# A change to a kernel

A Trainium2 kernel in raw Bass for eight cores. Each change is traced through the code before it is run; then its result is given, and at the end why.

## The inputs

From the reference program:

~~~python
D_MODEL = 1024
BATCH = 4
SEQ = 4096
DEPTH = 2
DEC_BATCH = 32
DEC_SEQ = 32
PAST_LEN = 4096
CHUNK = 64
N_MIXERS = 2
N_ATTN_LAYERS = (DEPTH + 1) // 2
N_GMLP_LAYERS = DEPTH // 2
HEAD_DIM = 64
N_HEADS = D_MODEL // HEAD_DIM
N_KV_HEADS = 4
GQA_GROUP = N_HEADS // N_KV_HEADS
WINDOW = 128
WIN_CHUNKS = WINDOW // CHUNK
QKV_DIM = (N_HEADS + 2 * N_KV_HEADS) * HEAD_DIM
GMLP_CHUNK = 128
GMLP_HALF = 3 * D_MODEL
GMLP_GROUPS = 8
GMLP_GROUP_DIM = GMLP_HALF // GMLP_GROUPS
D_FF = 4 * D_MODEL
PLE_DIM = 256
EPS = 1e-6
NEG_INF = -1e30
kernel_name = 'hybrid_swa_sink_gmlp_stream_step'
def setup_inputs(seed: int = 0) -> dict:
    key = jax.random.key(seed)
    ks = jax.random.split(key, 24)
    f32 = jnp.float32
    nrm = lambda k, shape, scale: jax.random.normal(k, shape, f32) * scale
    win_rows = min(WINDOW, PAST_LEN)
    return {
        'x_prompt': nrm(ks[0], (BATCH, SEQ, D_MODEL), 1.0),
        'x_sample': nrm(ks[1], (DEC_BATCH, DEC_SEQ, D_MODEL), 1.0),
        'p_prompt': nrm(ks[2], (DEPTH, BATCH, SEQ, PLE_DIM), 1.0),
        'p_sample': nrm(ks[3], (DEPTH, DEC_BATCH, DEC_SEQ, PLE_DIM), 1.0),
        'cache_k': nrm(ks[4], (N_ATTN_LAYERS, DEC_BATCH, win_rows, N_KV_HEADS, HEAD_DIM), 1.0),
        'cache_v': nrm(ks[5], (N_ATTN_LAYERS, DEC_BATCH, win_rows, N_KV_HEADS, HEAD_DIM), 1.0),
        'g_mix': 1.0 + nrm(ks[6], (DEPTH, D_MODEL), 0.05),
        'g_ffn': 1.0 + nrm(ks[7], (DEPTH, D_MODEL), 0.05),
        'g_ple': 1.0 + nrm(ks[8], (DEPTH, D_MODEL), 0.05),
        'attn_w_qkv': nrm(ks[9], (N_ATTN_LAYERS, D_MODEL, QKV_DIM), D_MODEL ** -0.5),
        'attn_q_norm': 1.0 + nrm(ks[10], (N_ATTN_LAYERS, HEAD_DIM), 0.05),
        'attn_k_norm': 1.0 + nrm(ks[11], (N_ATTN_LAYERS, HEAD_DIM), 0.05),
        'attn_sinks': nrm(ks[12], (N_ATTN_LAYERS, N_HEADS), 1.0),
        'attn_w_o': nrm(ks[13], (N_ATTN_LAYERS, N_HEADS * HEAD_DIM, D_MODEL), (N_HEADS * HEAD_DIM) ** -0.5),
        'gmlp_w_uv': nrm(ks[14], (N_GMLP_LAYERS, D_MODEL, 2 * GMLP_HALF), D_MODEL ** -0.5),
        'gmlp_v_norm': 1.0 + nrm(ks[15], (N_GMLP_LAYERS, GMLP_HALF), 0.05),
        'gmlp_w_s': nrm(ks[16], (N_GMLP_LAYERS, GMLP_GROUPS, GMLP_CHUNK, GMLP_CHUNK), 0.5 * GMLP_CHUNK ** -0.5),
        'gmlp_b_s': 1.0 + nrm(ks[17], (N_GMLP_LAYERS, GMLP_GROUPS, GMLP_CHUNK), 0.02),
        'gmlp_w_out': nrm(ks[18], (N_GMLP_LAYERS, GMLP_HALF, D_MODEL), GMLP_HALF ** -0.5),
        'ffn_w1': nrm(ks[19], (DEPTH, D_MODEL, D_FF), D_MODEL ** -0.5),
        'ffn_w2': nrm(ks[20], (DEPTH, D_FF, D_MODEL), D_FF ** -0.5),
        'ple_w_proj': nrm(ks[21], (DEPTH, PLE_DIM, D_MODEL), PLE_DIM ** -0.5),
        'ple_w_gate': nrm(ks[22], (DEPTH, D_MODEL, D_MODEL), D_MODEL ** -0.5),
    }
~~~

## The kernel

This version passes the check below. Parts that the changes do not touch are left out, as marked.

~~~python
from contextlib import ExitStack
import numpy as np
import concourse.bass as bass
import concourse.mybir as mybir
from concourse.bass_utils import run_bass_kernel_spmd
F32 = mybir.dt.float32
BF16 = mybir.dt.bfloat16
AF = mybir.ActivationFunctionType
ALU = mybir.AluOpType
AX = mybir.AxisListType
EPS = 1e-6
N_HEADS = 16
SLOPES = [2.0 ** (-8.0 * (h + 1) / N_HEADS) for h in range(N_HEADS)]
NEG = -32768.0
NST = 2
TPS = 8
TP = TPS * 128
TMAX = TP + 128
NTOK = NST * TP + 128
NWB = 6
SLOT = 4096
AW = 73728 // 2
CN_G = 0
CN_QK = 48
CN_QS = 50
CN_SINK = 58
CN_VG = 74
CN_N = 98
GCOL = {"n0": 0, "nh": 0, "gn": 8, "fn0": 16, "fn1": 24, "pn0": 32, "pn1": 40}
def groups_of(st):
    return [(0, 512), (512, 512)] + ([(TP, 128)] if st == NST - 1 else [])
def tiles_of(t0, n):
    return range(t0 // 128, (t0 + n) // 128)
def norm_tail(st, ph, gi):
    out = [("rs", st, ph, gi)]
    if not ph.startswith("fn"):
        out += [("ap", st, ph, gi, c) for c in range(8)]
    return out
def merged(*parts):
    live = [[list(p), float(t), 0.0] for p, t in parts]
    out = []
    while live:
        s = min(live, key=lambda x: x[2] / x[1])
        if not s[0]:
            live.remove(s)
            continue
        steps, cost = s[0].pop(0)
        s[2] += cost
        out += steps
    return out
def flat(bundles):
    return [s for steps, _ in bundles for s in steps]
def qkv_bundles(st, gi, n, halo=False):
    out, wait = [], []
    chunks = [("kp", st, gi, p) for p in range(2)]
    tiles = [0] if halo else list(tiles_of(*groups_of(st)[gi]))
    cost = 8 * max(n, 128)
    for c in chunks:
        out.append(([c + (0,)] + wait + [c + (1,)], cost))
        wait = [("hb",) + c]
    for t in tiles:
        out.append(([("vp", st, gi, t)] + wait, 8 * 256))
        wait = []
    if not halo:
        for c in range(8):
            q = ("qp", st, gi, c)
            out.append(([q + (0,)] + wait + [q + (1,)], cost))
            wait = [("hb",) + q]
    out.append((wait, 0))
    return out
def rest_norm_bundles(st):
    out = []
    todo = ([("nh", "h")] if st == 0 else []) + [("n0", gi) for gi in range(1, len(groups_of(st)))]
    for ph, gi in todo:
        for c in range(8):
            out.append(([("sq", st, ph, gi, c)] + ([("nm", st, ph, gi, c - 1)] if c else []), 1024))
        out.append(([("nm", st, ph, gi, 7)] + norm_tail(st, ph, gi), 0))
    return out
def attn_bundles(st, tiles):
    units = [(t, g) for t in tiles for g in range(4)]
    out = []
    for i in range(len(units) + 3):
        if i < len(units):
            for half in range(2):
                out.append(([("sc", st) + units[i] + (half,)], 1024))
        if 2 <= i < len(units) + 2:
            out.append(([("pv", st) + units[i - 2]], 1024))
        if i >= 3 and units[i - 3][1] == 3:
            out.append(([("tr", st, units[i - 3][0])], 1024))
    return out
def sample_bundles(st):
    out = []
    for g in range(4):
        for kt in range(5):
            out.append(([("ss", st, g, kt)], 1024))
        out.append(([("spv", st, g)], 2560))
    out.append(([("tr", st, TPS)], 1024))
    return out
def wo_bundles(st, gi, n):
    out = []
    for dc in range(8):
        steps = [("wo", st, gi, dc), ("cp", st, "fn0", gi, dc), ("sq", st, "fn0", gi, dc)]
        if dc >= 2:
            steps.append(("nm", st, "fn0", gi, dc - 2))
        out.append((steps, 8 * max(n, 128)))
    out.append(([("nm", st, "fn0", gi, 6), ("nm", st, "fn0", gi, 7)] + norm_tail(st, "fn0", gi), 0))
    return out
def blocks8(kind, st, tag, ph, ng):
    seq = [(dc, gi) for dc in range(6) for gi in range(ng)] + [(dc, gi) for gi in range(ng) for dc in (6, 7)]
    out, wait = [], []
    for dc, gi in seq:
        out.append((kind, st) + tag + (dc, gi))
        out += wait
        if kind == "wx":
            out.append(("cp", st, ph, gi, dc))
        out.append(("sq", st, ph, gi, dc))
        wait = [("nm", st, ph, gi, dc)] + (norm_tail(st, ph, gi) if dc == 7 else [])
    return out, wait
def ffn_steps(st, l, wait):
    ng = len(groups_of(st))
    out = []
    for f in range(32):
        for gi in range(ng):
            out.append(("w1", st, l, f, gi))
            out += wait
            wait = []
    more, wait = blocks8("w2", st, (l,), "pn%d" % l, ng)
    return out + more, wait
def ple_bundles(st, l, gi, n, wait):
    out = []
    for dc in range(8):
        steps = [("pg", st, l, gi, dc)]
        if dc == 1 or (dc == 0 and n < 512):
            steps += wait
            wait = []
        if l == 0 and dc >= 1:
            steps.append(("sq", st, "gn", gi, dc - 1))
        if l == 0 and dc >= 2:
            steps.append(("nm", st, "gn", gi, dc - 2))
        out.append((steps, 10 * max(n, 128)))
    wait = []
    if l == 0:
        wait = [("sq", st, "gn", gi, 7), ("nm", st, "gn", gi, 6), ("nm", st, "gn", gi, 7)] + norm_tail(st, "gn", gi)
    return out, wait
def gmlp_steps(st, wait):
    grp = groups_of(st)
    ng = len(grp)
    out = []
    for gi in range(ng):
        for j in range(2):
            for i, t in enumerate(tiles_of(*grp[gi])):
                out.append(("vv", st, gi, j, t))
                if wait and i == 1:
                    out += wait
                    wait = []
    for j in range(2, 8):
        for gi in range(ng):
            out += [("vv", st, gi, j, t) for t in tiles_of(*grp[gi])]
    out += [("rv", st, gi) for gi in range(ng)]
    queue = []
    for g in range(8):
        for j in range(3):
            for gi in range(ng):
                out.append(("uu", st, g, j, gi))
                queue.append(("sp", st, g, j, gi))
                if len(queue) > 6:
                    out.append(queue.pop(0))
    out += queue
    more, wait = blocks8("wx", st, (), "fn1", ng)
    return out + more, wait
def stage_order(st):
    last = st == NST - 1
    grp = groups_of(st)
    ng = len(grp)
    out = [("begin", st)]
    if st == 0:
        for c in range(8):
            out += [("sq", 0, "n0", 0, c), ("nm", 0, "n0", 0, c)]
        out += norm_tail(0, "n0", 0)
    out += merged((qkv_bundles(st, 0, 512), 65536 + 8192), (rest_norm_bundles(st), 9500 * (ng - 1)))
    if st == 0:
        out += flat(qkv_bundles(0, "h", 128, halo=True))
    rest = [b for gi in range(1, ng) for b in qkv_bundles(st, gi, grp[gi][1])]
    out += merged((attn_bundles(st, range(0, 4)), 58000), (rest, 74000 * (1.25 if last else 1)))
    out += merged((attn_bundles(st, range(4, 8)), 58000), (wo_bundles(st, 0, 512), 33000))
    if not last:
        out.append(("halo", st))
        out += flat(wo_bundles(st, 1, 512))
    else:
        out += merged((sample_bundles(st), 31000), (wo_bundles(st, 1, 512), 33000))
        out += flat(wo_bundles(st, 2, 128))
    steps, wait = ffn_steps(st, 0, [])
    out += steps
    for gi in range(ng):
        bundles, wait = ple_bundles(st, 0, gi, grp[gi][1], wait)
        out += flat(bundles)
    steps, wait = gmlp_steps(st, wait)
    out += steps
    steps, wait = ffn_steps(st, 1, wait)
    out += steps
    for gi in range(ng):
        bundles, wait = ple_bundles(st, 1, gi, grp[gi][1], wait)
        if not last and gi == 1:
            pre = [([("sq", 1, "n0", 0, c)] + ([("nm", 1, "n0", 0, c - 1)] if c else []), 1500) for c in range(8)]
            pre.append(([("nm", 1, "n0", 0, 7)] + norm_tail(1, "n0", 0), 1500))
            out += merged((bundles, 41000), (pre, 24000))
        else:
            out += flat(bundles)
    return out
ORDER = [s for st in range(NST) for s in stage_order(st)]
class Count:
    def __init__(self):
        self.n = 0
        self.at = {}
    def mark(self, key):
        self.n += 1
        self.at[key] = self.n
    def __getitem__(self, key):
        return self.at[key]
WBLOCKS = []
for _st in range(NST):
    WBLOCKS += [("wkv", _st), ("wq0", _st), ("wq1", _st), ("wo0", _st), ("wo1", _st)]
    for _l in range(2):
        if _l == 1:
            WBLOCKS += [("v%d" % j, _st) for j in range(8)]
            WBLOCKS += [("u%d" % j, _st) for j in range(8)]
            WBLOCKS += [("x%d" % j, _st) for j in range(8)]
        WBLOCKS += [("a%d%d" % (_l, j), _st) for j in range(8)]
        WBLOCKS += [("b%d%d" % (_l, j), _st) for j in range(8)]
        WBLOCKS += [("p%d" % _l, _st), ("g%d0" % _l, _st), ("g%d1" % _l, _st)]
WIDX = {b: i for i, b in enumerate(WBLOCKS)}
def weights_of(s):
    k, st = s[0], s[1]
    if k in ("kp", "vp"):
        return ["wkv"]
    if k == "qp":
        return ["wq%d" % (s[3] // 4)]
    if k == "wo":
        return ["wo%d" % (s[3] // 4)]
    if k == "w1":
        return ["a%d%d" % (s[2], s[3] // 4)]
    if k == "w2":
        return ["b%d%d" % (s[2], s[3])]
    if k == "pg":
        return ["p%d" % s[2], "g%d%d" % (s[2], s[4] // 4)]
    if k == "vv":
        return ["v%d" % s[3]]
    if k == "uu":
        return ["u%d" % s[2]]
    if k == "wx":
        return ["x%d" % s[2]]
    return []
BANK = {}
FULL = {}
STAT = Count()
SQ = Count()
SQREL = {}
RS = Count()
AP = Count()
NA = Count()
RH = Count()
AD = Count()
ADREL = {}
HID = Count()
H = Count()
PU = {}
PUREL = {}
PR = Count()
US = Count()
SSQ = Count()
RVD = Count()
RVA = Count()
GN = Count()
VG = Count()
WLAST = {}
def tabulate():
    used = [0] * 8
    filled = [0] * 8
    ring = {}
    def take(key, banks, name=None):
        name = name or tuple(banks)
        i = ring.get(name, 0)
        ring[name] = i + 1
        b = banks[i % len(banks)]
        used[b] += 1
        BANK[key] = (b, used[b])
        if key[0] not in ("rs", "hb"):
            filled[b] += 1
            FULL[key] = filled[b]
    pool = None
    pu = 0
    holder = {}
    for s in ORDER:
        k, st = s[0], s[1]
        if k == "begin":
            pool = [0, 1, 2]
        elif k == "sq":
            SQ.mark(("nm",) + s[1:])
        elif k == "cp":
            NA.mark(s)
        elif k == "nm":
            if s[4] == 0:
                bank = 5 if s[2] == "nh" else 3 if s[2] == "fn0" else 3 + s[3]
                take(("rs",) + s[1:4], [bank])
            STAT.mark(s)
            SQREL[SQ[s]] = STAT.n
        elif k == "rs":
            RS.mark(s)
        elif k == "ap":
            AP.mark(s)
        elif k in ("kp", "qp"):
            if s[4] == 0:
                take(s[:4], pool)
            else:
                SQ.mark(("hb",) + s[:4])
# ... lines 316 to 322 left out
        elif k == "vp":
            take(s, pool)
        elif k == "sc":
            take(s, [4, 5])
# ... lines 327 to 334 left out
        elif k == "ss":
            if s[2] == 0 and s[3] == 0:
                pu = 0
            take(s, [4, 5])
# ... lines 339 to 342 left out
        elif k == "wo":
            take(s, pool)
        elif k == "w1":
            pool = [0, 1, 2, 6, 7]
            take(s, pool)
            AD.mark(s)
            HID.mark(s)
            ADREL[AD.n] = ("hid", s)
        elif k == "w2":
            take(s, pool)
            H.mark(s)
        elif k == "pg":
            take(s + ("p",), pool)
            take(s + ("g",), pool)
            AD.mark(s)
            H.mark(s)
            ADREL[AD.n] = ("h", s)
        elif k == "vv":
            take(s, pool)
            SSQ.mark(s)
        elif k == "rv":
# ... lines 364 to 371 left out
        elif k == "uu":
            take(s, pool)
            US.mark(s)
        elif k == "sp":
            take(s, pool)
            PR.mark(s)
        elif k == "wx":
            take(s, pool)
        job = {"pg": s + ("g",)}.get(k, s[:4] if k in ("kp", "qp") else s)
        for name in weights_of(s):
            WLAST[name, st] = job
tabulate()
UKEY = {n: s[1:] for s, n in US.at.items()}
def build_program():
    nc = bass.Bass("TRN2", target_bir_lowering=False)
    def din(name, shape):
        return nc.dram_tensor(name, list(shape), F32, kind="ExternalInput").ap()
    def dout(name, shape):
        return nc.dram_tensor(name, list(shape), F32, kind="ExternalOutput").ap()
# ... lines 391 to 401 left out
    bsd = din("bsd", [1024])
    cbias = din("cbias", [128, 9, 128])
    w_q = din("w_q", [2, 128, 8, 512])
    w_kv = din("w_kv", [128, 8, 512])
# ... lines 406 to 421 left out
    def sem(name):
        return es.enter_context(nc.semaphore(name))
    def sb(name, shape, dt):
        return es.enter_context(nc.sbuf_tensor(name, list(shape), dt))
    hT = sb("hT", [128, 8, TMAX], F32)
    nT = sb("nT", [128, 8, TMAX], BF16)
    pT = sb("pT", [128, 2, TMAX], BF16)
    sqr = [sb(f"sq{i}", [128, 512], BF16) for i in range(3)]
    adr = [sb(f"ad{i}", [128, 512], F32) for i in range(3)]
    tp = sb("tp", [128, 512], F32)
    tph = [tp[:, 256 * i:256 * i + 256].bitcast(BF16) for i in range(2)]
    rs_t = sb("rstd", [128, TMAX], F32)
    bias4 = sb("bias4", [128, 9, 128], BF16)
    WtT = sb("WtT", [128, 2, 8, 128], BF16)
    bbc = sb("bbc", [128, 1024], F32)
# ... lines 437 to 450 left out
    pb = [es.enter_context(nc.psum_tensor(f"pb{i}", [128, 512], F32)) for i in range(8)]
    def carve(lo, shape, dt):
        n = int(np.prod(shape))
        if dt == F32:
            ap = arena[:, lo // 2:lo // 2 + 2 * n].bitcast(F32)
            assert lo + 4 * n <= 2 * AW
        else:
            ap = arena[:, lo // 2:lo // 2 + n]
            assert lo + 2 * n <= 2 * AW
        if len(shape) == 2:
            ap = ap.rearrange("p (a b) -> p a b", a=shape[0])
        elif len(shape) == 3:
            ap = ap.rearrange("p (a b c) -> p a b c", a=shape[0], b=shape[1])
        return ap
    qT = carve(0, [8, TMAX], BF16)
    kz = carve(18432, [4, TMAX], BF16)
# ... lines 467 to 479 left out
    SLB = 9 * 384 * 2
# ... lines 481 to 509 left out
    kvi = sem("kv_cleared")
    wl = [sem(f"w_loaded{i}") for i in range(NWB)]
    xl = [[sem(f"x_loaded{gi}_{c}") for c in range(8)] for gi in range(3)]
    ys = [[sem(f"y_stored{gi}_{c}") for c in range(8)] for gi in range(2)]
    ys2 = sem("y_stored2")
    xpl = [sem(f"xp_loaded{c}") for c in range(8)]
    cnl = sem("cn_loaded")
    hhl = sem("halo_x_loaded")
    bl = sem("bias_loaded")
    pl = sem("p_loaded")
    wsl = sem("spatial_loaded")
# ... lines 521 to 524 left out
    N_INI = 9
    def span_all(st):
        return TP + (128 if st == NST - 1 else 0)
    P_LOADS = {(0, 0): 16, (0, 1): 32, (1, 0): 48, (1, 1): 64}
    def xcount(st, gi):
        return 16 * (st + 1) if gi < 2 else 16
    def wslot(name, st):
        i = WIDX[name, st]
        return i % NWB, 16 * (i // NWB + 1)
    def wview(name, st, a, b):
        return wring[WIDX[name, st] % NWB][:, 0:a * b].rearrange("p (c f) -> p c f", c=a)
    def hview(s, c):
        _, st, ph, gi = s[:4]
        t0, n = (0, 128) if gi == "h" else groups_of(st)[gi]
        if ph == "nh":
            return hTh[:, c, :]
        if ph == "n0" and st == 1 and gi == 0:
            return xp[:, c, :]
        return hT[:, c, t0:t0 + n]
    def rsview(ph, gi, t0, n):
        return rs_t[:, TP:TP + 128] if ph == "nh" else rs_t[:, t0:t0 + n]
    def span(st, gi):
        return (0, 128) if gi == "h" else groups_of(st)[gi]
    def kjob(st, t, g):
        if t < 0:
            return ("kp", 0, "h", g // 2)
        return ("kp", st, next(i for i, x in enumerate(groups_of(st)) if t in tiles_of(*x)), g // 2)
    def vjob(st, t):
        if t < 0:
            return ("vp", 0, "h", 0)
        return ("vp", st, next(i for i, x in enumerate(groups_of(st)) if t in tiles_of(*x)), t)
    def gi_of(st, t):
        return next(i for i, x in enumerate(groups_of(st)) if t in tiles_of(*x))
    def kv_of(st, t, g):
        if t < 0:
            return khal[:, g, :], vhal[:, g, :]
        return kz[:, g, t * 128:(t + 1) * 128], va[:, t, g, :]
    def pe_program():
        pe = nc.tensor
        seen = set()
        def first(key):
            new = key not in seen
            seen.add(key)
            return new
        def weights(name, st, a, b):
            if first((name, st)):
                slot, value = wslot(name, st)
                pe.wait_ge(wl[slot], value)
            return wview(name, st, a, b)
        def bank(job):
            b, n = BANK[job]
            if n > 1:
                pe.wait_ge(ev[b], n - 1)
            return pb[b], full[b]
        def evicted(job):
            if first(("evicted", job)):
                b, n = BANK[job]
                pe.wait_ge(ev[b], n)
        def normed(st, ph, gi, c):
            if first(("ap", st, ph, gi, c)):
                pe.wait_ge(aps, AP["ap", st, ph, gi, c])
        def copied(st, ph, gi, c):
            if first(("cp", st, ph, gi, c)):
                pe.wait_ge(nas, NA["cp", st, ph, gi, c])
        pe.wait_ge(inis, N_INI)
        for s in ORDER:
            k, st = s[0], s[1]
            if k == "nm":
                _, _, ph, gi, c = s
                n = span(st, gi)[1]
                b, use = BANK["rs", st, ph, gi]
                if c == 0 and use > 1:
                    pe.wait_ge(ev[b], use - 1)
                i = SQ[s]
                pe.wait_ge(sqs, i)
                pe.matmul(pb[b][:, 0:n], ones_d[:], sqr[(i - 1) % 3][:, 0:n], start=(c == 0), stop=(c == 7)).then_inc(stat, 1)
            elif k in ("kp", "qp"):
# ... lines 602 to 610 left out
                for kc in range(4 * half, 4 * half + 4):
                    normed(st, "nh" if gi == "h" else "n0", gi, kc)
                    x = nTh[:, kc, :] if gi == "h" else nT[:, kc, t0:t0 + n]
                    ins = pe.matmul(out[:, 0:n], w[:, kc, f0:f0 + 128], x, start=(kc == 0), stop=(kc == 7))
                if half:
                    ins.then_inc(done, 1)
            elif k == "hb":
# ... lines 618 to 620 left out
                pe.wait_ge(sqs, i)
                pe.matmul(out[:, 0:n], blk1[:], sqr[(i - 1) % 3][:, 0:n], start=True, stop=True).then_inc(stat, 1)
            elif k == "vp":
                _, _, gi, t = s
                w = weights("wkv", st, 8, 512)
                out, done = bank(s)
                for kc in range(8):
                    normed(st, "nh" if gi == "h" else "n0", gi, kc)
                    x = nTh[:, kc, :] if gi == "h" else nT[:, kc, t * 128:(t + 1) * 128]
                    ins = pe.matmul(out[:, 0:256], x, w[:, kc, 256:512], start=(kc == 0), stop=(kc == 7))
                ins.then_inc(done, 1)
            elif k == "sc":
                _, _, t, g, half = s
                if st == 0 and t == 0:
                    if first("bias"):
                        pe.wait_ge(bl, 16)
                if first(("kv", st)):
                    pe.wait_ge(kvi, 3 * (st + 1))
                if t == 0 and st == 1 and first("halo"):
                    pe.wait_ge(halos, 2)
                pbi = 2 if (st == 0 and t == 0) else 0
                out, done = bank(s)
                pe.matmul(out[:], identb[:], bias4[:, pbi:pbi + 2, :].rearrange("p a b -> p (a b)").unsqueeze(1).to_broadcast([128, 2, 256]), start=True, stop=False)
                for hl in range(2):
                    c = (g // 2) * 4 + 2 * half + hl
                    evicted(("qp", st, gi_of(st, t), c))
                    for kt in range(2):
                        if t - 1 + kt >= 0 or st == 0:
                            evicted(kjob(st, t - 1 + kt, g))
                        o = hl * 256 + kt * 128
                        ins = pe.matmul(out[:, o:o + 128], kv_of(st, t - 1 + kt, g)[0], qT[:, c, t * 128:(t + 1) * 128], start=False, stop=(hl == 1 and kt == 1))
                ins.then_inc(done, 1)
            elif k == "pv":
# ... lines 654 to 666 left out
            elif k == "ss":
# ... lines 668 to 675 left out
                bi = 5 + kt if kt < 4 else 4
                pe.matmul(out[:], identb[:], bias4[:, bi, :].unsqueeze(1).to_broadcast([128, 4, 128]), start=True, stop=False)
                for hh in range(4):
                    c = (g // 2) * 4 + hh
# ... lines 680 to 724 left out
            elif k == "w2":
# ... lines 726 to 729 left out
                for f in range(32):
                    if f in (0, 28, 29, 30, 31) and first(("hid", st, l, gi, f)):
                        pe.wait_ge(hids, HID["w1", st, l, f if f else 27, gi])
                    ins = pe.matmul(out[:, 0:n], w[:, f, :], hid[:, f, t0:t0 + n], start=(f == 0), stop=(f == 31))
# ... lines 734 to 766 left out
            elif k == "sp":
# ... lines 768 to 772 left out
                for i, t in enumerate(tiles_of(t0, n)):
                    if first(("gn", st, t)):
                        pe.wait_ge(gns, GN[st, t])
                    ins = pe.matmul(out[:, i * 128:(i + 1) * 128], gvn[g][:, t, j * 128:(j + 1) * 128], WtT[:, 1 if t == TPS else 0, g, :], start=True, stop=True)
                ins.then_inc(done, 1)
            elif k == "wx":
# ... lines 779 to 782 left out
                for f in range(24):
                    if f in (0, 21, 22, 23) and first(("prd", st, gi, f)):
                        j = f if f else 20
                        pe.wait_ge(prs, PR["sp", st, j // 3, j % 3, gi])
                    ins = pe.matmul(out[:, 0:n], w[:, f, :], prd[f // 3][:, f % 3, t0:t0 + n], start=(f == 0), stop=(f == 23))
                ins.then_inc(done, 1)
    def act_program():
        act = nc.scalar
        def square(key, src, n):
            i = SQ[key]
            if i > 3:
                act.wait_ge(stat, SQREL[i - 3])
            act.activation(sqr[(i - 1) % 3][:, 0:n], src, AF.Square).then_inc(sqs, 1)
        def ad_slot(key):
            i = AD[key]
            if i > 3:
                how, of = ADREL[i - 3]
                if how == "job":
                    b, n = BANK[of]
                    act.wait_ge(ev[b], n)
                elif how == "hid":
                    act.wait_ge(hids, HID[of])
                else:
                    act.wait_ge(hs, H[of])
            return adr[(i - 1) % 3]
# ... lines 808 to 810 left out
        for s in ORDER:
            k, st = s[0], s[1]
            if k == "sq":
                _, _, ph, gi, c = s
                t0, n = span(st, gi)
                if ph == "nh":
                    act.wait_ge(hhl, 16)
                elif ph == "n0" and st == 1 and gi == 0:
                    act.wait_ge(xpl[c], 16)
                elif ph == "n0":
                    act.wait_ge(xl[gi][c], xcount(st, gi))
                elif ph == "fn0":
                    b, use = BANK["wo", st, gi, c]
# ... lines 824 to 829 left out
                else:
                    act.wait_ge(hs, H["w2", st, int(ph[2]), c, gi])
                square(("nm",) + s[1:], hview(s, c), n)
            elif k == "cp":
                _, _, ph, gi, c = s
# ... lines 835 to 838 left out
                act.activation(nT[:, c, t0:t0 + n], hT[:, c, t0:t0 + n], AF.Copy, scale=cnt[:, g:g + 1]).then_inc(nas, 1)
            elif k == "rs":
                _, _, ph, gi = s
                t0, n = span(st, gi)
                r = rsview(ph, gi, t0, n)
                b, use = BANK[s]
                act.wait_ge(stat, STAT["nm", st, ph, gi, 7])
                act.activation(r, pb[b][:, 0:n], AF.Ln, bias=epsb[:], scale=1.0).then_inc(ev[b], 1)
                act.wait_ge(ev[b], use)
# ... lines 848 to 862 left out
            elif k == "vp":
                _, _, gi, t = s
                b, use = BANK[s]
                act.wait_ge(full[b], FULL[s])
                if gi != "h" and st == NST - 1 and t >= TPS - 1:
                    act.activation(stg[t - TPS + 1], pb[b][:, 0:256], AF.Copy).then_inc(nvst, 1)
                o = vhal[:, :, 0:64] if gi == "h" else va[:, t, :, 0:64]
                act.activation(o, pb[b][:, 0:256].rearrange("p (g d) -> p g d", g=4), AF.Copy).then_inc(ev[b], 1)
            elif k in ("sc", "ss"):
                b, use = BANK[s]
                slot, half = PU[s]
                if PUREL[s] is not None:
                    pvb, _ = BANK[PUREL[s]]
                    act.wait_ge(full[pvb], FULL[PUREL[s]])
# ... lines 877 to 914 left out
    def dve_program():
# ... lines 916 to 930 left out
        for s in ORDER:
            k, st = s[0], s[1]
            if k == "begin":
# ... lines 934 to 940 left out
                dve.wait_ge(kvi, 3 + 4 * st)
            elif k == "ap":
                _, _, ph, gi, c = s
                t0, n = span(st, gi)
                dve.wait_ge(rss, RS["rs", st, ph, gi])
                o = nTh[:, c, :] if ph == "nh" else nT[:, c, t0:t0 + n]
                g = GCOL[ph] + c
                dve.scalar_tensor_tensor(o, hview(s, c), cnt[:, g:g + 1], rsview(ph, gi, t0, n), ALU.mult, ALU.mult).then_inc(aps, 1)
            elif k == "hb":
# ... lines 950 to 957 left out
                else:
                    if sj == NST - 1 and gi in (1, 2):
                        which, off = (1, 0) if gi == 2 else (0, n - 128)
                        dve.scalar_tensor_tensor(kf32[:, which, p, :], x[:, off:off + 128], cnt[:, CN_QK + 1:CN_QK + 2], r[:, off:off + 128], ALU.mult, ALU.mult).then_inc(kfs, 1)
# ... lines 962 to 982 left out
            elif k == "tr":
# ... lines 984 to 986 left out
                dve.tensor_copy(qT[:, :, t * 128:(t + 1) * 128], pb[b][:].bitcast(BF16).rearrange("p (c q) -> p c q", c=8)).then_inc(ev[b], 1)
            elif k == "halo":
                dve.wait_ge(ev[BANK[kjob(st, TPS - 1, 2)][0]], BANK[kjob(st, TPS - 1, 2)][1])
                dve.tensor_copy(khal[:], kz[:, :, TP - 128:TP]).then_inc(halos, 1)
# ... lines 991 to 1000 left out
            elif k == "w1":
# ... lines 1002 to 1004 left out
                r = adr[(AD[s] - 1) % 3]
                if st == NST - 1 and l == 0 and f == 0:
                    dve.wait_ge(outs, 80)
                if st == NST - 1 and l == 1 and f == 0:
                    dve.wait_ge(gst[0], 64)
                    dve.wait_ge(gst[1], 64)
                if f == 0 and l == 0 and st == 0:
                    dve.wait_ge(setup2, 2)
                dve.wait_ge(ev[b], use)
                dve.tensor_tensor(hid[:, f, t0:t0 + n], r[:, 0:n], r[:, 0:n], ALU.mult).then_inc(hids, 1)
            elif k == "w2":
                _, _, l, dc, gi = s
                t0, n = span(st, gi)
                b, use = BANK[s]
                dve.wait_ge(rss, RS["rs", st, "fn%d" % l, gi])
                dve.wait_ge(full[b], FULL[s])
                if H[s] > 1:
                    dve.wait_ge(hs, H[s] - 1)
                dve.tensor_tensor(tp[:, 0:n], pb[b][:, 0:n], rs_t[:, t0:t0 + n], ALU.mult).then_inc(ev[b], 1)
                dve.wait_ge(ev[b], use)
                dve.tensor_tensor(hT[:, dc, t0:t0 + n], tp[:, 0:n], hT[:, dc, t0:t0 + n], ALU.add).then_inc(hs, 1)
            elif k == "pg":
                _, _, l, gi, dc = s
                t0, n = span(st, gi)
                b, use = BANK[s + ("p",)]
                bg, useg = BANK[s + ("g",)]
                r = adr[(AD[s] - 1) % 3]
                dve.wait_ge(ev[bg], useg)
                dve.tensor_tensor(r[:, 0:n], pb[b][:, 0:n], r[:, 0:n], ALU.mult).then_inc(ev[b], 1)
                dve.wait_ge(ev[b], use)
                dve.tensor_tensor(hT[:, dc, t0:t0 + n], hT[:, dc, t0:t0 + n], r[:, 0:n], ALU.add).then_inc(hs, 1)
            elif k == "vv":
                _, _, gi, j, t = s
                b, use = BANK[s]
                if SSQ[s] > 2:
                    dve.wait_ge(ssqs, SSQ[s] - 2)
                dve.wait_ge(ev[b], use)
                x = gvn[j][:, t, :]
                dve.scalar_tensor_tensor(tph[SSQ[s] % 2][:, 0:384], x, 1.0, x, ALU.mult, ALU.mult, accum_out=ssq_t[:, t * 8 + j:t * 8 + j + 1]).then_inc(ssqs, 1)
            elif k == "rv":
                tl = tiles_of(*span(st, s[2]))
                gi = s[2]
                for t in tl:
                    dve.wait_ge(ssqs, SSQ["vv", st, gi, 7, t])
                    dve.reduce_sum(rsv_t[:, t:t + 1], ssq_t[:, t * 8:(t + 1) * 8], axis=AX.X).then_inc(rvd, 1)
                dve.wait_ge(rva, RVA[s + ("exp",)])
                for t in tl:
                    if t == TPS:
                        for j in range(8):
                            dve.wait_ge(vgl[j % 2], 16 * (j // 2 + 1))
                            dve.scalar_tensor_tensor(vgr[j % 2], gvn[j][:, t, :], rsv_t[:, t:t + 1], vgr[j % 2], ALU.mult, ALU.mult).then_inc(vgs, 1)
                        dve.wait_ge(vgs, 8)
                    v = gvall[:, :, t * 384:(t + 1) * 384]
                    dve.tensor_scalar(v, v, rsv_t[:, t:t + 1], None, ALU.mult).then_inc(gns, 1)
            elif k == "sp":
                _, _, g, j, gi = s
                t0, n = span(st, gi)
                cc = 3 * g + j
                b, use = BANK[s]
                if PR[s] > 2:
                    dve.wait_ge(prs, PR[s] - 2)
                dve.wait_ge(full[b], FULL[s])
                sg = tph[PR[s] % 2]
                i = 32 if gi == 2 else 128
                x = pb[b][:, 0:n].rearrange("p (t i) -> p t i", i=i)
                bias = bbc[:, g * 128:g * 128 + i].unsqueeze(1).to_broadcast([128, n // i, i])
                dve.scalar_tensor_tensor(sg[:, 0:n].rearrange("p (t i) -> p t i", i=i), x, cnt[:, CN_VG + cc:CN_VG + cc + 1], bias, ALU.mult, ALU.add).then_inc(ev[b], 1)
                dve.wait_ge(ev[b], use)
                ub, un = BANK[("uu",) + s[1:]]
                dve.wait_ge(ev[ub], un)
                u = uring[(US[("uu",) + s[1:]] - 1) % 8]
                dve.tensor_tensor(prd[g][:, j, t0:t0 + n], u[:, 0:n], sg[:, 0:n], ALU.mult).then_inc(prs, 1)
    def pool_program():
        pool = nc.gpsimd
        pool.memset(adr[0][:, 0:128], 0.0).then_inc(pinis, 1)
        pool.wait_ge(pinis, 1)
        pool.affine_select(out=adr[0][:, 0:128], in_=adr[0][:, 0:128], pattern=[[-1, 128]], compare_op=ALU.not_equal, fill=1.0, base=0, channel_multiplier=1).then_inc(pinis, 1)
        source = {"wkv": w_kv, "wq0": w_q[0], "wq1": w_q[1], "wo0": w_o[0], "wo1": w_o[1]}
        for j in range(8):
            source.update({"v%d" % j: w_v[j], "u%d" % j: w_u[j], "x%d" % j: w_x[j]})
            for l in range(2):
                source.update({"a%d%d" % (l, j): w_1[l, j], "b%d%d" % (l, j): w_2[l, j]})
        for l in range(2):
            source.update({"p%d" % l: w_p[l], "g%d0" % l: w_g[l, 0], "g%d1" % l: w_g[l, 1]})
        def load_p(st, l):
            n = span_all(st)
            pool.dma_start(out=pT[:, :, 0:n], in_=pTd[l, :, :, st * TP:st * TP + n]).then_inc(pl, 16)
        for i, (name, st) in enumerate(WBLOCKS):
            src = source[name]
            if i >= NWB:
                gone = WBLOCKS[i - NWB]
                b, _ = BANK[WLAST[gone]]
                pool.wait_ge(full[b], FULL[WLAST[gone]])
                if gone == ("g01", 0):
                    load_p(0, 1)
                elif gone == ("g11", 0):
                    load_p(1, 0)
                    pool.dma_start(out=kcz, in_=ckz.rearrange("p b g k -> p b (g k)")).then_inc(kcl, 16)
                    pool.wait_ge(kvi, 7)
                    for b4 in range(4):
                        pool.dma_start(out=vca[:, b4, :, 0:64], in_=cvv[:, b4, :, :]).then_inc(kcl, 16)
                elif gone == ("g01", 1):
                    load_p(1, 1)
            a, f = src.shape[1], src.shape[2]
            pool.dma_start(out=wview(name, st, a, f), in_=src).then_inc(wl[i % NWB], 16)
            if i == NWB - 1:
                pool.dma_start(out=bias4[:], in_=cbias).then_inc(bl, 16)
                load_p(0, 0)
    def sp_program():
        sp = nc.sync
        def load_x(st, gi, c):
            t0, n = groups_of(1)[gi]
            sp.dma_start(out=hT[:, c, t0:t0 + n], in_=xT[:, c, st * TP + t0:st * TP + t0 + n]).then_inc(xl[gi][c], 16)
        sp.dma_start(out=cnt[:], in_=cn).then_inc(cnl, 16)
        for c in range(8):
            load_x(0, 0, c)
        sp.dma_start(out=hTh, in_=xhT).then_inc(hhl, 16)
        for c in range(8):
            load_x(0, 1, c)
        sp.dma_start(out=wsf, in_=wsT.rearrange("s p g i -> p s g i")).then_inc(wsl, 16)
        sp.dma_start(out=trl, in_=trilT).then_inc(wsl, 16)
        sp.dma_start(out=bbc[:], in_=bsd.partition_broadcast(128)).then_inc(wsl, 16)
        sp.dma_start(out=nks0, in_=ck[:, 32:128, :]).then_inc(outs, 16)
        sp.dma_start(out=nvs0, in_=cv[:, 32:128, :]).then_inc(outs, 16)
        for c in range(8):
            load_x(1, 2, c)
        for s in ORDER:
            k, st = s[0], s[1]
            if k == "vp" and s[2] != "h" and st == NST - 1 and s[3] >= TPS - 1:
                i = s[3] - TPS + 1
                sp.wait_ge(nvst, i + 1)
                sp.dma_start(out=nvs1 if i else nvp, in_=stg[i]).then_inc(outs, 16)
            elif k == "hb" and s[1:] == ("kp", NST - 1, 2, 1):
                sp.wait_ge(kfs, 4)
                sp.dma_start(out=nkT, in_=kf32).then_inc(outs, 16)
            elif k == "rv" and s[2] == 2:
                for j in range(10):
                    if j >= 2:
                        sp.wait_ge(vgs, j - 1)
                        sp.dma_start(out=gvs[:, (j - 2) * 384:(j - 1) * 384], in_=vgr[j % 2]).then_inc(gst[j % 2], 16)
                    if j < 8:
                        if j >= 2:
                            sp.wait_ge(gst[j % 2], 16 * (j // 2))
                        else:
                            b, _ = BANK["vv", st, 0, 0, 0]
                            sp.wait_ge(full[b], FULL["vv", st, 0, 0, 0])
                        sp.dma_start(out=vgr[j % 2], in_=vgd[j * 384:(j + 1) * 384].partition_broadcast(128)).then_inc(vgl[j % 2], 16)
            elif k == "w2" and s == ("w2", 0, 1, 7, 1):
                sp.wait_ge(hs, H[s])
                for c in range(8):
                    sp.dma_start(out=xp[:, c, :], in_=xT[:, c, TP:TP + 512]).then_inc(xpl[c], 16)
            elif k == "pg" and s[2] == 1:
                _, _, _, gi, dc = s
                t0, n = span(st, gi)
                sp.wait_ge(hs, H[s])
                sp.dma_start(out=yT[:, dc, st * TP + t0:st * TP + t0 + n], in_=hT[:, dc, t0:t0 + n]).then_inc(ys[gi][dc] if gi < 2 else ys2, 16)
                if st == 0 and dc == 7:
                    for c in range(8):
                        sp.wait_ge(ys[gi][c], 16)
                        load_x(1, gi, c)
        for gi in range(2):
            for c in range(8):
                sp.wait_ge(ys[gi][c], 32)
        sp.wait_ge(ys2, 128)
        sp.wait_ge(outs, 80)
        for i in range(2):
            sp.wait_ge(gst[i], 64)
    sp_program()
    pool_program()
    act_program()
    dve_program()
    pe_program()
    es.close()
    return nc
def _const_inputs(is_second_half):
    kk = np.arange(128)[:, None]
    qq = np.arange(128)[None, :]
    own = np.where((kk // 64) <= (qq // 64), -np.abs(qq - kk), NEG).astype(np.float32)
    prev = np.where((qq < 64) | (kk >= 64), -(qq + 128 - kk), NEG).astype(np.float32)
    prev0 = prev if is_second_half else np.full((128, 128), NEG, np.float32)
    s_own = np.where((kk // 32) == (qq // 32), -np.abs(qq % 32 - kk % 32), NEG).astype(np.float32)
    sc = [np.where((qq // 32) == b, -((qq % 32) + 128 - kk), NEG).astype(np.float32) for b in range(4)]
    cbias = np.stack([prev, own, prev0, own, s_own] + sc, axis=1).astype(np.float32)
    trilT = (np.arange(128)[:, None] <= np.arange(128)[None, :]).astype(np.float32)
    p = np.arange(128)[:, None]
    c = np.arange(8)[None, :]
    h = 4 * (2 * (c // 4) + p // 64) + c % 4
    qscale = (1.0 / (8.0 * np.array(SLOPES, np.float64)[h])).astype(np.float32)
    return np.ascontiguousarray(cbias), trilT, qscale
_PROG = {}
def make_in_maps(inp, n_cores):
    f = lambda a: np.ascontiguousarray(np.asarray(a, dtype=np.float32))
    seq = 4096
    half = seq // 2
    xp = f(inp["x_prompt"]); xs_ = f(inp["x_sample"]); pp = f(inp["p_prompt"]); ps_ = f(inp["p_sample"])
    ckk = f(inp["cache_k"])[0]; cvv = f(inp["cache_v"])[0]
    def kblocks(w, cols):
        k, n = w.shape
        return np.ascontiguousarray(w.reshape(k // 128, 128, n // cols, cols).transpose(2, 1, 0, 3))
    w_qkv = f(inp["attn_w_qkv"])[0]
    hperm = [4 * (2 * (c // 4) + hf) + c % 4 for c in range(8) for hf in range(2)]
    wq = w_qkv[:, :1024].reshape(1024, 16, 64)[:, hperm, :].reshape(1024, 1024)
    w_uv = f(inp["gmlp_w_uv"])[0]
    w1 = f(inp["ffn_w1"]); w2 = f(inp["ffn_w2"]); wg = f(inp["ple_w_gate"]); wp = f(inp["ple_w_proj"])
    w_s = f(inp["gmlp_w_s"])[0]
    wsT = np.zeros((2, 128, 8, 128), np.float32)
    wsT[0] = w_s.transpose(2, 0, 1)
    for b in range(4):
        wsT[1, 32 * b:32 * b + 32, :, 32 * b:32 * b + 32] = w_s[:, 0:32, 0:32].transpose(2, 0, 1)
    cols = lambda v: f(v).reshape(-1, 128).T
    qk = np.stack([np.tile(f(inp["attn_q_norm"])[0], 2), np.tile(f(inp["attn_k_norm"])[0], 2)], 1)
    shared = dict(
        vgd=f(inp["gmlp_v_norm"])[0], wsT=wsT, bsd=f(inp["gmlp_b_s"])[0].reshape(-1),
        w_q=kblocks(wq, 512), w_kv=kblocks(w_qkv[:, 1024:], 512)[0], w_o=kblocks(f(inp["attn_w_o"])[0], 512),
        w_1=np.stack([kblocks(w1[l], 512) for l in range(2)]), w_2=np.stack([kblocks(w2[l], 128) for l in range(2)]),
        w_p=np.stack([kblocks(wp[l], 1024)[0] for l in range(2)]), w_g=np.stack([kblocks(wg[l], 512) for l in range(2)]),
        w_v=kblocks(w_uv[:, 3072:], 384), w_u=kblocks(w_uv[:, :3072], 384), w_x=kblocks(f(inp["gmlp_w_out"])[0], 128),
    )
    tok = lambda a: np.ascontiguousarray(a.reshape(a.shape[0], -1, 128).transpose(2, 1, 0))
    maps = []
    for core in range(n_cores):
# ... lines 1226 to 1244 left out
        m["trilT"] = trilT
        m["cbias"] = cb
        maps.append(m)
    return maps
def assemble(results, n_cores):
# ... lines 1250 to 1274 left out
def kernel(**inputs):
    n_cores = 8
    if "p" not in _PROG:
        _PROG["p"] = build_program()
    nc = _PROG["p"]
    in_maps = make_in_maps(inputs, n_cores)
    res = run_bass_kernel_spmd(nc, in_maps, core_ids=list(range(n_cores)))
    return assemble(res.results, n_cores)
~~~

## The check

Each version is built for the chip and then run in the instruction-level simulator with its race detector on. The run must end, and the outputs must be finite and agree with the reference within bounds. A version can fail by a data race, a semaphore race, a deadlock, NaN or inf, wrong values, a read of memory that it has not written, or a refusal by the build. The simulator fills memory that was never written with NaN and refuses most reads of bytes that still belong to an earlier tile.

## Change 1, to the kernel above

~~~diff
--- before.py
+++ after.py
@@ -177,9 +177,16 @@
         for c in range(8):
             out += [("sq", 0, "n0", 0, c), ("nm", 0, "n0", 0, c)]
         out += norm_tail(0, "n0", 0)
-    out += merged((qkv_bundles(st, 0, 512), 65536 + 8192), (rest_norm_bundles(st), 9500 * (ng - 1)))
+    norms = rest_norm_bundles(st)
+    qkv = qkv_bundles(st, 0, 512)
     if st == 0:
-        out += flat(qkv_bundles(0, "h", 128, halo=True))
+        out += merged((qkv[:10], 32768), (norms[:9], 8192))
+        qkv = qkv[10:] + qkv_bundles(0, "h", 128, halo=True)
+        out += flat(b for pair in zip(qkv, norms[9:], strict=True) for b in pair)
+    else:
+        out += flat(qkv[:9])
+        for i in range(6):
+            out += flat(qkv[9 + i:10 + i] + norms[3 * i:3 * i + 3])
     rest = [b for gi in range(1, ng) for b in qkv_bundles(st, gi, grp[gi][1])]
     out += merged((attn_bundles(st, range(0, 4)), 58000), (rest, 74000 * (1.25 if last else 1)))
     out += merged((attn_bundles(st, range(4, 8)), 58000), (wo_bundles(st, 0, 512), 33000))
@@ -198,15 +205,18 @@
     out += steps
     steps, wait = ffn_steps(st, 1, wait)
     out += steps
+    gates = []
     for gi in range(ng):
         bundles, wait = ple_bundles(st, 1, gi, grp[gi][1], wait)
-        if not last and gi == 1:
-            pre = [([("sq", 1, "n0", 0, c)] + ([("nm", 1, "n0", 0, c - 1)] if c else []), 1500) for c in range(8)]
-            pre.append(([("nm", 1, "n0", 0, 7)] + norm_tail(1, "n0", 0), 1500))
-            out += merged((bundles, 41000), (pre, 24000))
-        else:
-            out += flat(bundles)
-    return out
+        gates += [list(steps) for steps, _ in bundles]
+    if not last:
+        for c in range(8):
+            gates[4 + c].append(("sq", 1, "n0", 0, c))
+            gates[6 + c].append(("nm", 1, "n0", 0, c))
+        gates[14].append(("rs", 1, "n0", 0))
+        for c in range(8):
+            gates[14 + c // 4].append(("ap", 1, "n0", 0, c))
+    return out + [s for steps in gates for s in steps]
 ORDER = [s for st in range(NST) for s in stage_order(st)]
 class Count:
     def __init__(self):
@@ -1106,9 +1116,15 @@
                 elif gone == ("g01", 1):
                     load_p(1, 1)
             a, f = src.shape[1], src.shape[2]
+            if i == 0:
+                for c in range(4):
+                    pool.wait_ge(xl[0][c], 16)
+            if i == 3:
+                pool.dma_start(out=bias4[:], in_=cbias).then_inc(bl, 16)
+                for c in range(8):
+                    pool.wait_ge(xl[1][c], 16)
             pool.dma_start(out=wview(name, st, a, f), in_=src).then_inc(wl[i % NWB], 16)
             if i == NWB - 1:
-                pool.dma_start(out=bias4[:], in_=cbias).then_inc(bl, 16)
                 load_p(0, 0)
     def sp_program():
         sp = nc.sync
@@ -1118,9 +1134,13 @@
         sp.dma_start(out=cnt[:], in_=cn).then_inc(cnl, 16)
         for c in range(8):
             load_x(0, 0, c)
+        sp.wait_ge(wl[WIDX["wq0", 0]], 16)
         sp.dma_start(out=hTh, in_=xhT).then_inc(hhl, 16)
+        sp.wait_ge(wl[WIDX["wq1", 0]], 16)
         for c in range(8):
             load_x(0, 1, c)
+        for c in range(8):
+            sp.wait_ge(xl[1][c], 16)
         sp.dma_start(out=wsf, in_=wsT.rearrange("s p g i -> p s g i")).then_inc(wsl, 16)
         sp.dma_start(out=trl, in_=trilT).then_inc(wsl, 16)
         sp.dma_start(out=bbc[:], in_=bsd.partition_broadcast(128)).then_inc(wsl, 16)
~~~

### Trace

1. The diff, hunk by hunk.
 - `stage_order`, start: replaces one `merged` of `qkv_bundles(st, 0, 512)` and `rest_norm_bundles(st)` with fixed interleavings, one for each `st`. Touches the `sqr` ring, `sqs`/`stat`, `adr`, banks 0-2 and 3-5, and `nT`.
 - `stage_order`, end: `gates` list; the stage-1 `n0` norm is placed at gates 4 to 15 of the layer-1 PLE. Touches `xp`, bank 3, `rs_t[:, 0:512]`, `nT[:, :, 0:512]`.
 - `pool_program`: waits on `xl[0][0..3]` before block 0; `bias4` load moved to i=3; waits on `xl[1][0..7]` there.
 - `sp_program`: waits on the `wl` of wq0 and wq1, and on `xl[1]`.

2. Lengths, st 0. `qkv_bundles(0, 0, 512)` gives kp x2, vp x4 (tiles 0-3), qp x8, and a final wait: 15. `qkv[:10]` is kp0, kp1, vp0-3, qp0-3. The norms are nh (9) and n0 gi 1 (9), so `norms[9:]` has 9. `qkv[10:]` has 5; the halo call gives kp x2, vp x1 and an empty tail: 4. 5+4 = 9, so `strict=True` raises nothing. In st 1 the norms are gi 1 and gi 2, 18 bundles; `qkv[:9]` plus six single bundles covers 15, and 3*6 covers 18. No bundle is lost.

3. Does the three-slot `sqr` ring still turn? A square i waits `stat >= SQREL[i - 3]`. Trouble arises if PE can reach the freeing `nm`/`hb` only after ACT passes square i.
 - st 0, merge: kp or qp costs 4096/32768 = 1/8, vp 1/16, norm 1024/8192 = 1/8. The order is kp0, S0, kp1, S1, vp0, S2, vp1, vp2, S3, vp3, qp0, S4, qp1, S5, qp2, S6, qp3, S7, tail. With vp0 carrying hb of kp1, only one q/k square and two norm squares are ever pending; each third-older square has its consumer earlier in `ORDER`.
 - st 0, pairs: squares Q4, S0, Q5, S1, Q6, S2. S0 frees on Q3, whose `hb` is inside the qp4 bundle. S1 frees on Q4, `hb` in the qp5 bundle. Q6 frees on S0, whose `nm` follows S1 directly. Last: Qh0, S5, Qh1, S6, S7. S5 frees on S3 (`nm` after S4), and S7 on S5 (`nm` after S6). All are earlier.

4. st 1 groups are different. i=0 gives Q3, S0, S1 nm0, S2 nm1, then the qp4 bundle with `hb` of Q3. S2 is three after Q3, and `hb` Q3 lies later in `ORDER` than S2. Does that lock ACT against PE?
 - ACT stops at S2 until `stat` counts `hb` Q3. PE must run nm0, nm1, (qp4, 0), then hb Q3.
 - nm0 and nm1 need `sqs` for S0 and S1. S1 frees on Q2, whose `hb` is in the qp3 bundle, before S0. Both are issued by ACT before S2.
 - (qp4, 0) takes a bank from pool [0, 1, 2]; the pool jobs are consecutive, so it follows qp1. Its eviction belongs to hb qp1, from the qp2 bundle, before S0 on ACT and DVE.
 - `hb` Q3 needs `sqs >= i` for Q3, issued before S0, and its own bank free. The line choosing hb's bank is left out (316 to 322); any earlier hb, up to Q2, stands before S0 on ACT, so its eviction does not lie behind S2.
 PE therefore reaches hb Q3 and ACT resumes: a stall, not a cycle. After it, Q4 frees on S0, S3 on S1, S4 on S2, all done; S5 repeats the pattern against Q4, with (qp5, 0) following qp2.

5. Remaining st 1 groups. i=2: Q5, S6, S7; S7 frees on S5, nm5 earlier. Then nm7, rs, eight aps. i=3: Q6 with gi 2 S0-S2, S2 waiting on Q6; PE's (qp7, 0) follows qp4, and hb qp4 precedes. i=4: S5 waits on Q7, whose hb is the next bundle alone. The accumulations sit in banks 4 (gi 1) and 5 (gi 2), and st 0 uses 5 and 4. The old merge opened these same banks amid `hb`, and `take` numbers them anew from `ORDER`, so PE's `ev` wait for `c == 0` follows the new order.

6. Is halo data ready? Halo kp/vp call `normed(st, "nh", ...)`. `ap` nh closes the first merge, before the pairs. Its sq waits `hhl` 16, and hTh is now loaded after wq0: a DMA dependency only. n0 gi 1 aps come last, yet their first consumers are in `rest`, later still.

7. Gates, st 0: ng=2, 16 gates. sq c goes to gates[4+c] (4..11), nm c to gates[6+c] (6..13), rs to 14, ap 0-3 to 14, ap 4-7 to 15. Gate 6 reads pg, nm0, sq2: for c=0 nm is appended before c=2's sq. sq3 frees on sq0, with nm0 in gate 6. The leftover pn1 `wait` is inserted in gate 1, before all this, so pn1 gi 1's squares are consumed. In st 1 three groups are only flattened.

8. Does starting at gate 4 read xp before it is written? ACT waits `xpl[c]` 16; SP issues these after `hs >= H[("w2", 0, 1, 7, 1)]`, before any pg item in SP's order. No circle: that hs precedes gate 0 on DVE. Bank 3 was last used for pn1 gi 0, evicted by its `rs`; pg uses pool [0, 1, 2, 6, 7].

9. Overwrites. `rs` writes `rs_t[:, 0:512]` on ACT at gate 14. Earlier readers are the pn1 gi 0 aps and fn1 w2 on DVE; PE's gi 0 gates needed the aps, and the gate result reaches ACT before DVE's `ev[bg]`. The ACT pg lines are left out, but `dve.wait_ge(ev[bg], useg)` shows a preceding evictor. `ap` writes `nT[:, c, 0:512]` on DVE after pg (1, 6), whose `ev[bg]` wait puts PE past every gi 0 matmul; the PSUM page of the Trainium skill says matmuls complete in program order. `load_x(1, 0, c)` may land in hT meanwhile, but `hview` for st 1 gi 0 gives `xp`.

10. Pool and SP circle? SP issues `load_x(0, 0, c)` unconditionally; Pool passes i=0 at 16. Pool loads wkv, wq0, wq1 into slots 0, 1, 2. SP waits wl[1] >= 16 and wl[2] >= 16, both reached by DMA alone, then issues hTh and x gi 1. Pool's i=3 waits xl[1] >= 16, which follows. The wsf/trl/bbc loads wait on the same DMAs, so the setup that reads them is late but reachable.

11. Can another increment meet these waits? wl[1]'s second load is i=7, after Pool passed i=3, which needs x gi 1, which SP issues after both wl waits. xl[0] and xl[1] rise to 32 only from st-0 pg stores, behind all first weights. Each wait asks for a full 16 from one DMA; the DMA page calls only the full 16 landed data.

12. `bias4` is loaded earlier, on the same queue; PE still waits `bl` 16. It replaces no wait. hTh and wsf may share arena bytes in left-out lines; the added SP waits only add order after DMAs and remove none.

13. Weighing. Nothing printed fails. The riskiest place is the st 1 square S2 reusing Q3's slot ahead of Q3's `hb` in `ORDER`; it closes through PE's `sqs` wait in `hb`, whose inputs all precede S2 on ACT. Remaining doubt lies in the left-out hb, ACT and arena lines. The forecast is a pass.

Verdict before the run: it passes the check (chance of passing: 90 in 100).

### Result

The version passed the check. It also gave the right result on a Trainium2 chip.

## Why change 1 passed

A near version deadlocked:

~~~text
DeadlockException: Deadlock detected!
simulate(): machine quiescent with 5 timeline(s) still parked — deadlock:
  Core 0: PE waits for ACT, ACT waits for PE.
  Core 0: PE is stuck at I-8497 (EventSemaphore, just before kernel.py:653): evicted4 (Sem112) is 1 and must be >= 2. ACT I-729 (Activation, kernel.py:891) would add 1, but comes 2 instructions after I-727, where ACT is stuck; 82 more instructions would add to it.
  Core 0: ACT is stuck at I-727 (EventSemaphore, just before kernel.py:891): full4 (Sem104) is 1 and must be >= 2. PE I-8502 (Matmult, kernel.py:661) would add 1, but comes 5 instructions after I-8497, where PE is stuck; 72 more instructions would add to it.
[cut]
~~~

From that version to this one:

~~~diff
--- before.py
+++ after.py
@@ -179,14 +179,14 @@
         out += norm_tail(0, "n0", 0)
     norms = rest_norm_bundles(st)
+    qkv = qkv_bundles(st, 0, 512)
     if st == 0:
-        out += merged((qkv_bundles(0, 0, 512), 65536 + 8192), (norms[:9], 8192))
-        out += flat(qkv_bundles(0, "h", 128, halo=True))
-        norms = norms[9:]
+        out += merged((qkv[:10], 32768), (norms[:9], 8192))
+        qkv = qkv[10:] + qkv_bundles(0, "h", 128, halo=True)
+        out += flat(b for pair in zip(qkv, norms[9:], strict=True) for b in pair)
     else:
-        out += flat(qkv_bundles(st, 0, 512))
-    rest = []
-    for gi in range(1, ng):
-        rest += norms[:9] + qkv_bundles(st, gi, grp[gi][1])
-        norms = norms[9:]
+        out += flat(qkv[:9])
+        for i in range(6):
+            out += flat(qkv[9 + i:10 + i] + norms[3 * i:3 * i + 3])
+    rest = [b for gi in range(1, ng) for b in qkv_bundles(st, gi, grp[gi][1])]
     out += merged((attn_bundles(st, range(0, 4)), 58000), (rest, 74000 * (1.25 if last else 1)))
     out += merged((attn_bundles(st, range(4, 8)), 58000), (wo_bundles(st, 0, 512), 33000))
~~~

The rule comes from the code. `take` numbers each bank's uses in `ORDER`, and PE waits for `ev[b]` to reach the use before. An `n0` norm of group 1 accumulates in bank 4 (`3 + s[3]`) from nm 0 until its `rs`, and `sc` takes `[4, 5]`. So no `sc` that takes bank 4 may fall between nm 0 and `rs`.

The near version put `norms[:9]` into `rest`, which `merged` mixes with `attn_bundles`. Recounting the merge for stage 0: the first `sc` is use 1 of bank 4, nm 0 is use 2, and the next bank-4 `sc` is use 3 with FULL 2. PE then waits for `ev[4] >= 2`, which only the norm's `rs` was meant to supply. On ACT that `rs` stands after the same `sc`, which waits for `full4 >= 2`. The message shows both values at 1 and required to be 2. The last diff keeps the line count and change 1 adds ten lines above this code, so kernel.py:653 and 661 are the two `pe.matmul` lines of the `sc` branch, and PE's wait is this `sc`.

Here `zip(qkv, norms[9:], strict=True)` and the six-trip loop finish every accumulation and `rs` of `norms` before the line `merged((attn_bundles(st, range(0, 4)), 58000), (rest, ...))`. The original merge with `qkv_bundles` kept the same order.

The trace in hindsight. The forecast was right, but the main risk was not closed. Step 5 put the accumulations in banks 4 and 5 and asked only about the old merge; it never set `take(s, [4, 5])` of `sc` beside them. Step 13 named reuse of a `sqr` slot as riskiest, which closes, while the near run broke on bank 4. Recounted, the merge order in step 3, the 9 against 9 in step 2, the slot chains of steps 4 and 5, and gates 4 to 15 in step 7 all hold. Steps 4, 9, 10 and 12 leaned on left-out hb, ACT, setup or arena lines. The pass settles those doubts for the simulator, and the chip run gave the right result.

To carry over. When an accumulation is moved in a static instruction order, list every other job that takes its PSUM bank and check that none falls between its first matmul and its eviction, since counted waits follow that order on both engines.
